# A change to a kernel

A Trainium2 kernel in raw Bass. Each change is traced through the code before it is run; then its result is given, and at the end why.

## The inputs

From the reference program:

~~~python
D_MODEL = 1024
BATCH = 1
SEQ = 512
DEPTH = 2
DEC_BATCH = 1
DEC_SEQ = 512
PAST_LEN = 128
N_MIXERS = 2
RMS_EPS = 1e-6
NEG_BIG = -1e30
A_GROUPS = ((128, 1), (512, 4), (2048, 16))
A_HEADS = 8
A_HEAD_DIM = 128
A_GROUP_WIDTH = A_HEADS * A_HEAD_DIM
A_BRANCH = A_GROUP_WIDTH
A_IN = len(A_GROUPS) * 3 * A_GROUP_WIDTH + A_BRANCH
ALIBI_MAX_EXP = 8.0
B_HEADS = 16
B_NOPE = 64
B_ROPE = 32
B_V = 64
B_Q_LORA = 384
B_KV_LORA = 256
B_BRANCH = B_HEADS * B_V
B_IN = B_Q_LORA + B_KV_LORA + B_ROPE + B_BRANCH
ROPE_THETA = 10000.0
Q_BLOCK = 128
kernel_name = "hybrid_dilated_mla_encoder"
_drawn_inputs = setup_inputs
def setup_inputs(seed: int = 0) -> dict:
    key = jax.random.key(seed)
    ks = jax.random.split(key, 13)
    n_a = (DEPTH + 1) // 2
    n_b = DEPTH // 2
    f32 = jnp.float32
    def nrm(k, shape, scale):
        return jax.random.normal(k, shape, f32) * scale
    return {
        "x_prompt": nrm(ks[0], (BATCH, SEQ, D_MODEL), 1.0),
        "x_sample": nrm(ks[1], (DEC_BATCH, DEC_SEQ, D_MODEL), 1.0),
        "norm_g": 1.0 + nrm(ks[2], (DEPTH, D_MODEL), 0.01),
        "a_w_in": nrm(ks[3], (n_a, D_MODEL, A_IN), D_MODEL ** -0.5),
        "a_w_out": nrm(ks[4], (n_a, A_BRANCH, D_MODEL), A_BRANCH ** -0.5),
        "b_w_in": nrm(ks[5], (n_b, D_MODEL, B_IN), D_MODEL ** -0.5),
        "b_q_norm_g": 1.0 + nrm(ks[6], (n_b, B_Q_LORA), 0.01),
        "b_w_q_up": nrm(ks[7], (n_b, B_Q_LORA, B_HEADS * (B_NOPE + B_ROPE)), B_Q_LORA ** -0.5),
        "b_kv_norm_g": 1.0 + nrm(ks[8], (n_b, B_KV_LORA), 0.01),
        "b_w_kv_up": nrm(ks[9], (n_b, B_KV_LORA, B_HEADS * (B_NOPE + B_V)), B_KV_LORA ** -0.5),
        "b_w_out": nrm(ks[10], (n_b, B_BRANCH, D_MODEL), B_BRANCH ** -0.5),
        "final_norm_g": 1.0 + nrm(ks[11], (D_MODEL,), 0.01),
    }
def setup_inputs(seed=0):
    import zlib
    import numpy as np
    out = dict(_drawn_inputs(seed))
    spreads = {}
    factors = {'norm_g': 8.0, 'b_q_norm_g': 8.0, 'b_kv_norm_g': 8.0, 'final_norm_g': 5.65}
    for name, (base, spread) in spreads.items():
        noise = np.random.default_rng([zlib.crc32(name.encode()), seed]).standard_normal(out[name].shape)
        drawn = base * np.exp(spread * noise) if base else spread * noise
        out[name] = __import__('jax').numpy.asarray(drawn.astype(out[name].dtype))
    for name, factor in factors.items():
        out[name] = (out[name] * factor).astype(out[name].dtype)
    return out
~~~

## The kernel

This version passes the check below. Parts that the changes do not touch are left out, as marked.

~~~python
from contextlib import ExitStack
import concourse.bass as bass
from concourse import mybir
F32 = mybir.dt.float32
F32R = mybir.dt.float32r
ALU = mybir.AluOpType
ACT = mybir.ActivationFunctionType
AX = mybir.AxisListType
P = 128
D = 1024
KT = D // P
S = 512
NB = 2
QT = S // P
NT = NB * QT
HALF = D // 2
RMS_EPS = 1e-6
A_HEADS = 8
A_DIM = 128
A_SCALE = float(A_DIM) ** -0.5
HI, LO = 0, 1
# ... lines 22 to 28 left out
LOW = {w: n for n, w in enumerate(("a11", "s2", "a12", "s3", "s1", "a22", "s4"))}
# ... lines 30 to 33 left out
QUARTER = {"a11": (0, 0), "a12": (0, 1), "a21": (1, 0), "a22": (1, 1)}
# ... lines 35 to 38 left out
KH = KT // 2
# ... lines 40 to 93 left out
def pair_steps(r, order):
# ... lines 95 to 97 left out
    own = {
# ... lines 99 to 118 left out
for k_first in range(KH):
    FIRST_PAIR += [("scale", k_first), ("turn_tokens", 1, k_first)]
    FIRST_PAIR += [("rows", "t2", k_first - 1)] if k_first else [("lo", 0, "a12")]
FIRST_PAIR += [("rows", "t2", KH - 1), ("snap", 0), ("hi", 0, "s2"), ("lo", 0, "s2"), ("hi", 0, "s3"), ("hi", 0, "s1"),
               ("hi", 0, "a22"), ("load", 1, "a11"), ("product", 0, "p2")]
FIRST_PAIR += turn_tokens(2) + [("lo", 0, "s3"), ("lo", 0, "s1")] + [("rows", "t1", j) for j in range(QT)]
FIRST_PAIR += [("load", 1, "a12"), ("hi", 1, "a11"), ("product", 0, "p6")]
FIRST_PAIR += turn_tokens(3) + [("rows", "t4", j) for j in range(QT)] + [
# ... lines 127 to 130 left out
                                ("hi", 1, "a12"), ("hi", 1, "s1"), ("hi", 1, "s2"), ("lo", 1, "a11"), ("product", 0, "p4")]
FIRST_PAIR += turn_tokens(6) + [("sum", 0, "c21"), ("take", 0, "c21"), ("hi", 1, "a22"), ("product", 0, "p3"),
                                ("sum", 0, "c12"), ("mix", 1, "s4"), ("lo", 1, "s2"), ("lo", 1, "a12"), ("take", 0, "c12")]
# ... lines 134 to 141 stand in the diff
             "p7": [("fetch", 3), ("half", 0), ("group", 0)], "p5": [("fetch", 4), ("half", 1), ("group", 1)],
             "p4": [("fetch", 5)], "p3": []}
    out = []
    for s in pair_steps(NPAIR - 1, PRODUCTS):
        if s[0] == "product" and out:
            out += after[out_p]
        if s[0] == "product":
            out_p = s[2]
        if not (s[0] in ("load", "mix", "hi", "lo") and s[1] == NPAIR):
            out += [s]
# ... lines 152 to 160 stand in the diff
TAIL += [("part", t, 2) for t in FIVE]
for t_tail in range(2 * NT):
    if t_tail > 4:
        TAIL += [("part", t_tail, u) for u in range(3)]
    TAIL += [("part", t_tail, 3), ("rest", t_tail)]
    if t_tail % 2:
# ... lines 167 to 172 stand in the diff
assert [s for s in HEAD if s in TURNERS_A] == TURNERS_A
assert [s for s in TAIL if s in TURNERS_A] == TURNERS_A[:9]
TOKEN_TURNS = 28
# ... lines 176 to 206 left out
def stage_a(nc, io, X, after, ident, minus_half, x_loaded, x_at):
    with ExitStack() as ctx:
        def sb(name, shape, dt=F32):
            return ctx.enter_context(nc.sbuf_tensor(name, shape, dt))
        def sem(name):
            return ctx.enter_context(nc.semaphore(name))
        at = {"X": x_at}
        for name, size in (("hT", 7 * 2 * KH * S * 4), ("store", 2 * (3 * NB * S + 2 * S) * 4), ("w_low", 7 * KH * P * 4)):
            at[name] = -(-nc.sbuf_base // 32) * 32
            sb(f"{name}_place", [P, size // 4])
        def over(name, at, shape, dt):
# ... lines 218 to 223 stand in the diff
        vT = sb("vT", [P, S])
        gate = sb("gate", [P, NB, S])
        bias = sb("bias", [P, 8 * P])
# ... lines 227 to 232 left out
        rstd = sb("rstd", [P, NT])
# ... lines 234 to 261 left out
        rstd_ready = sem("rstd_ready")
# ... lines 263 to 265 left out
        raw_loaded = {q: sem(f"raw_loaded_{q}") for q in QUARTER}
        bias_loaded = sem("bias_loaded")
        mixed = sem("mixed")
        w_hi = {q: sem(f"w_hi_{q}") for q in LOW}
        w_split = {q: sem(f"w_split_{q}") for q in LOW}
# ... lines 271 to 278 left out
        turned = sem("turned")
# ... lines 280 to 294 left out
        group_loaded = [sem(f"group_loaded{i}") for i in range(len(GROUPS))]
        group_hi = sem("group_hi")
        group_split = [sem(f"group_split{i}") for i in range(2)]
        own_hi = sem("own_hi")
        own_split = sem("own_split")
# ... lines 300 to 305 stand in the diff
            if w == "a22":
                return w_late[:, :]
            return w_low[:, LOW["s2" if w == "a21" else w], :]
        def rows(half, b, j):
            return X[:, b * QT + j, half * HALF:(half + 1) * HALF]
        def raw_of(h, r, w):
            if is_first(h) and r == 0 and w in ("a11", "a12"):
                return part3[:, :] if w == "a11" else part2[:, :]
            return raw(w)
        def tokens(part, o, k):
            return hT[TOKENS.index(o)][:, part, k * S:(k + 1) * S]
        def group(u, part, width=KH * S):
# ... lines 318 to 334 left out
        def _(sp):
            def load(h, r, q):
                m, half = QUARTER[q]
                if not (is_first(h) and r == 0):
                    if q == "a22":
                        sp.wait_ge(w_split["a22"], pair_no(h, r))
# ... lines 341 to 346 left out
                sp.dma_start(raw_of(h, r, q), src.rearrange("o p c -> (o p) c")).then_inc(raw_loaded[q], 16)
            def fetch(u):
# ... lines 349 to 365 left out
            def body(h, steps):
                for s in steps:
# ... lines 368 to 374 left out
                    elif s[0] == "gated":
                        b = s[1]
                        sp.wait_ge(y_ready, h * 2 - 1 + b)
                        dst = io["y_heads"][bass.ds(h - 1, 1), b].rearrange("o p c -> (o p) c")
                        sp.dma_start(dst, gate[:, b, :]).then_inc(y_stored, 16)
            load(0, 0, "a11")
            sp.dma_start(g_row, io["norm_g"][0].partition_broadcast(P)).then_inc(g_loaded, 16)
            for i in range(QT, NT):
                load_rows(sp, io, X, x_loaded, i)
# ... lines 384 to 391 left out
            body(A_HEADS, TAIL[:TAIL.index(("part", 0, 0))])
            sp.wait_ge(sum_taken, A_HEADS * SUMS_OF_HEAD)
            for i in range(QT):
                load_rows(sp, io, X, x_loaded, i)
# ... lines 396 to 401 stand in the diff
                cols = slice(b * QT, (b + 1) * QT)
                pool.wait_ge(mean_ready, b + 1)
                pool.tensor_tensor(rstd[:, cols], ms[:, cols], minus_half[:, cols], ALU.pow).then_inc(rstd_ready, 1)
            def mix(w):
                if w == "s3":
                    pool.wait_ge(raw_loaded["a11"], 16)
                    pool.wait_ge(raw_loaded["a21"], 16)
                elif w == "s1":
                    pool.wait_ge(raw_loaded["a22"], 16)
                elif w == "s4":
                    pool.wait_ge(raw_loaded["a12"], 16)
# ... lines 413 to 415 left out
                pool.tensor_tensor(raw(w), raw_of(0, 0, one), raw_of(0, 0, two), op).then_inc(mixed, 1)
            def split(h, r, w):
                pool.wait_ge(w_hi[w], pair_no(h, r) + 1)
                if w == "s1":
                    pool.wait_ge(mixed, 4 * pair_no(h, r) + 3)
                pool.tensor_tensor(weight(LO, w), raw(w), weight(HI, w), ALU.subtract).then_inc(w_split[w], 1)
            def split_group(u):
                width = group_width(u)
                pool.wait_ge(group_hi, GROUPS_SPLIT.index(u) + 1)
                pool.tensor_tensor(group(u, LO, width), group_raw(u, width), group(u, HI, width),
                                   ALU.subtract).then_inc(group_split[0], 1)
            def take(h, r, c):
# ... lines 428 to 434 left out
                pool.tensor_tensor(lo, src, hi, ALU.subtract).then_inc(qk_lo, 1)
            def body(h, steps):
                for s in steps:
                    if s[0:2] == ("rows", "t4"):
                        j = s[2]
                        pool.wait_ge(row_sum, 2 * QT)
                        pool.tensor_tensor(row_sums[:, 3, j, :], rows(1, 0, j), row_sums[:, 0, j, :],
                                           ALU.subtract).then_inc(row_diff, 1)
# ... lines 443 to 446 left out
                    elif s[0] == "gate":
                        e, g = gate_e[:, s[1], :], gate[:, s[1], :]
                        pool.wait_ge(chained, h * len(CHAIN) + CHAIN.index(f"gate{s[1]}b") + 1)
                        pool.tensor_tensor(g, g, e, ALU.mult).then_inc(gate_ready, 1)
# ... lines 451 to 458 left out
            for j in range(QT):
                pool.wait_ge(rows_scaled, 2 * QT + j + 1)
                pool.tensor_tensor(row_sums[:, 1, j, :], rows(1, 1, j), rows(0, 1, j), ALU.subtract).then_inc(row_diff, 1)
# ... lines 462 to 468 left out
            pool.tensor_tensor(after["rstd"][:, 0:QT], after["ms"][:, 0:QT], minus_half[:, 0:QT],
                               ALU.pow).then_inc(rstd_ready, 1)
            pool.wait_ge(rstd_ready, NB + 1)
        @block.scalar
        def _(act):
            def square(i):
                act.wait_ge(x_loaded[i], 16)
                act.activation(store_raw[:, i * D:(i + 1) * D], X[:, i, :], ACT.Square, accum_out=ss[:, i:i + 1]).then_inc(squared, 1)
            def turn_tokens(n, k):
                at = n * KH + k
                act.wait_ge(turned, at + 1)
                act.activation(tokens(HI, TURNED_FIRST[n], k), norm_ps[at % 4][:, :], ACT.Copy).then_inc(turn_hi, 1)
            def split(h, r, w):
                n = pair_no(h, r)
                if w in QUARTER:
                    act.wait_ge(raw_loaded[w], 16 * (n + 1))
# ... lines 485 to 490 left out
                act.activation(weight(HI, w), raw_of(h, r, w), ACT.Copy).then_inc(w_hi[w], 1)
            def snap(h, r):
                act.wait_ge(product_done, product_no(h, r, "p1") + 1)
                if r == 0 and not is_first(h):
                    act.wait_ge(turned, turn_no(h - 1, ("v_turn", 1, 0)) + 1)
# ... lines 496 to 499 left out
                act.activation(part1[:, :], x_ps[:, :], ACT.Copy).then_inc(snapped, 1)
# ... lines 501 to 505 left out
            def first_output(h, r):
                act.wait_ge(product_done, product_no(h, r, "p2") + 1)
                ps = x_ps[:, :]
                if r < 3:
# ... lines 510 to 516 left out
                    act.activation(dst, ps, ACT.Copy).then_inc(qk_hi, 1)
# ... lines 518 to 551 left out
            def weigh_probs(h, b):
                act.wait_ge(scattered, h + 1)
                for g in range(2):
                    for t in range(QT):
                        scale = wt_blk[:, b, t:t + 1] if g == 0 else wt[:, 1, b, t:t + 1]
# ... lines 557 to 564 left out
            def turn(h, s, dst):
                act.wait_ge(turned, turn_no(h, s) + 1)
                act.activation(dst, turn_ps[turn_slot(s)][:, :], ACT.Copy).then_inc(turn_hi, 1)
# ... lines 568 to 625 left out
        def _(dve):
# ... lines 627 to 630 left out
            def scale(i, cols):
                dve.scalar_tensor_tensor(X[:, i, cols], X[:, i, cols], rstd[:, i:i + 1], g_row[:, cols], ALU.mult,
                                         ALU.mult).then_inc(rows_scaled, 1)
# ... lines 634 to 716 left out
            def edge_scores(rows, slot):
                for i, t in enumerate((0, QT - 1)):
                    half = rows[:, t, i * P:(i + 1) * P].rearrange("p (s j w) -> p s j w", s=2, j=QT)
# ... lines 720 to 728 left out
            def block_scores(h, n):
# ... lines 730 to 733 left out
                rows = prob[:, 0, b]
# ... lines 735 to 756 left out
            def maxima(h, g, b):
# ... lines 758 to 760 left out
                dve.tensor_scalar(negmax[:, g, b, :], st, -A_SCALE, None, ALU.mult).then_inc(negmax_ready, 1)
# ... lines 762 to 767 left out
            def joint_softmax(h):
# ... lines 769 to 771 left out
                dve.tensor_tensor(fac[:, 1], st_dil[:, :, :, 0], joint[:], ALU.subtract).then_inc(fac_in, 1)
# ... lines 773 to 778 left out
                dve.tensor_tensor(wt[:, 1], fac[:, 1], den[:, 1], ALU.mult).then_inc(weights_ready, 1)
            def turn(h, s, dst, hi):
                dve.wait_ge(turn_hi, turn_no(h, s) + 1)
                dve.tensor_tensor(dst, turn_ps[turn_slot(s)][:, :], hi, ALU.subtract).then_inc(turn_taken, 1)
            def split_group(u):
                width = group_width(u)
                dve.wait_ge(group_hi, GROUPS_SPLIT.index(u) + 1)
                dve.tensor_tensor(group(u, LO, width), group_raw(u, width), group(u, HI, width),
                                  ALU.subtract).then_inc(group_split[1], 1)
            def body(h, steps):
                for s in steps:
                    if s[0] == "turn_tokens":
                        turn_tokens(s[1], s[2])
                    elif s[0] == "scale":
                        if s[1] == 0:
                            dve.wait_ge(rstd_ready, 2)
# ... lines 795 to 824 left out
                    elif s[0] == "turn":
                        turn(h, s, pT[LO][:, s[2] % 2, :], pT[HI][:, s[2] % 2, :])
                    elif s[0] == "gated":
# ... lines 828 to 830 left out
                        dve.tensor_tensor(gate[:, b, :], o_ps[:, :], gate[:, b, :], ALU.mult).then_inc(y_ready, 1)
                    elif s[0] == "own":
                        b = s[1]
                        dve.wait_ge(own_hi, b + 1)
                        dve.tensor_tensor(out_rows(LO, A_HEADS - 1, b), gate[:, b, :], out_rows(HI, A_HEADS - 1, b),
                                          ALU.subtract).then_inc(own_split, 1)
                    elif s[0] == "rest":
                        t = s[1]
                        i, half = divmod(t, 2)
                        cols = slice(half * HALF, (half + 1) * HALF)
                        dve.wait_ge(out_done, t + 1)
# ... lines 842 to 847 stand in the diff
                                          ALU.add).then_inc(mean_ready, 1)
            rate(0)
            dve.wait_ge(rstd_ready, 1)
            dve.wait_ge(g_loaded, 16)
            for half in range(2):
                for i in range(QT):
                    scale(i, slice(half * HALF, (half + 1) * HALF))
# ... lines 855 to 860 left out
            body(A_HEADS, TAIL)
        @block.tensor
        def _(pe):
            def turn_tokens(n, k):
# ... lines 865 to 883 left out
                ins.then_inc(turned, 1)
            def product(h, r, p):
# ... lines 886 to 888 left out
                pe.wait_ge(w_split[w], n + 1)
# ... lines 890 to 919 left out
            def turn(h, s, tiles):
                at = turn_no(h, s)
                pe.wait_ge(turn_taken, at - 1)
                for i, tile in enumerate(tiles):
                    ins = pe.transpose(turn_ps[turn_slot(s)][:, i * P:(i + 1) * P], tile, ident[:, :])
                ins.then_inc(turned, 1)
# ... lines 926 to 1006 left out
            def output(t, heads):
                i, half = divmod(t, 2)
                b, j = divmod(i, QT)
                for h in heads:
# ... lines 1011 to 1016 left out
                    if h == 0 and t >= 5:
                        pe.wait_ge(out_taken, t - 4)
# ... lines 1019 to 1022 left out
                if heads[-1] == A_HEADS - 1:
                    ins.then_inc(out_done, 1)
# ... lines 1025 to 1046 left out
            body(A_HEADS, TAIL)
B_HEADS = 16
B_PAIRS = B_HEADS // 2
B_NOPE, B_ROPE, B_V = 64, 32, 64
B_QK = B_NOPE + B_ROPE
B_SCALE = float(B_QK) ** -0.5
CQ, CKV = 384, 256
KQ, KKV = CQ // P, CKV // P
GATES = (3, 4, 5, 6, 0, 1, 2, 7)
def stage_b_in(nc, io, X, after, ident, minus_half, keep):
    cT, kT, gateT = keep["cT"], keep["kT"], keep["gateT"]
    with ExitStack() as ctx:
        def sb(name, shape, dt=F32):
            return ctx.enter_context(nc.sbuf_tensor(name, shape, dt))
        def sem(name):
            return ctx.enter_context(nc.semaphore(name))
# ... lines 1063 to 1072 stand in the diff
        rope_tab = sb("rope_tab", [P, 2, QT, B_ROPE // 2])
        key_rope = scratch[:, 7 * D:8 * D].rearrange("p (i c) -> p i c", i=NT)
        spare = raw[:, KT * (CKV + B_ROPE):]
        rot = spare[:, 0:4 * QT * B_ROPE // 2].rearrange("p (m j c) -> p m j c", m=4, j=QT)
        kr_raw = spare[:, 4 * QT * B_ROPE // 2:4 * QT * B_ROPE // 2 + NT * B_ROPE].rearrange("p (i c) -> p i c", i=NT)
        ss, ms, rstd = after["ss"], after["ms"], after["rstd"]
# ... lines 1079 to 1083 left out
        raw_loaded = sem("b_raw_loaded")
        mean_ready = sem("b_mean_ready")
        rstd_ready = sem("b_rstd_ready")
        x_scaled = sem("b_x_scaled")
        turned = sem("b_turned")
        turn_hi = sem("b_turn_hi")
        turn_taken = sem("b_turn_taken")
        w_hi = sem("b_w_hi")
        w_split = sem("b_w_split")
# ... lines 1093 to 1110 left out
        ktiles = (KQ, KKV)
        TQ, TKV = NORM_TURNS, NORM_TURNS + NB * KQ
        TR = TKV + NB * KKV
        gate_at = (KT * widths[1], 0)
        first_q = slice(KT * P, KT * P + KQ * 2 * P)
        first_kv = slice(KT * P + KQ * 2 * P, KT * P + (KQ + KKV) * 2 * P)
# ... lines 1117 to 1121 left out
        def latent(c, i):
            wide, j = (CQ, CKV)[c], i % QT
            if i < QT:
                return early[:, j * wide:(j + 1) * wide]
            at = c * QT * CQ + j * wide
            return scratch[:, at:at + wide]
# ... lines 1128 to 1134 stand in the diff
            def load_gate(n):
                sp.dma_start(gateT[:, n, :], io["b_w_gate"][n]).then_inc(graw_loaded[n], 16)
            sp.wait_ge(w_split, KT)
            sp.dma_start(raw[:, 0:KT * widths[1]], io["b_w_ckv"]).then_inc(raw_loaded, 16)
            sp.wait_ge(turned, NORM_TURNS)
            load_gate(3)
            sp.dma_start(keep["raw_kv"][:, :], io["b_w_kv"][0]).then_inc(next_loaded, 16)
            sp.dma_start(keep["raw_q"][:, :], io["b_w_q"][0]).then_inc(next_loaded, 16)
            sp.wait_ge(w_split, 2 * KT)
# ... lines 1144 to 1147 left out
            sp.wait_ge(turned, TR)
            for n in range(3):
                load_gate(n)
            sp.wait_ge(turned, TR + NB)
            load_gate(7)
            sp.dma_start(table[:, :], io["rope_dim"]).then_inc(table_loaded, 16)
            sp.wait_ge(next_loaded, 32)
        @block.gpsimd
        def _(pool):
            cols = slice(QT, 2 * QT)
            pool.wait_ge(mean_ready, 1)
            pool.tensor_tensor(rstd[:, cols], ms[:, cols], minus_half[:, cols], ALU.pow).then_inc(rstd_ready, 1)
            pool.memset(key_rope, 0.0).then_inc(zeroed, 1)
            pool.wait_ge(zeroed, 1)
# ... lines 1162 to 1168 stand in the diff
                pool.tensor_tensor(stat[:, 2, c, i:i + 1], stat[:, 1, c, i:i + 1], minus_half[:, 0:1],
                                   ALU.pow).then_inc(lat_rstd, 1)
            for g in range(2, KT):
                pool.wait_ge(g_hi, g + 1)
                pool.tensor_tensor(gw_all(LO, g), gateT[:, GATES[g], :], gw_all(HI, g),
                                   ALU.subtract).then_inc(g_split_next, 1)
                if g == 4:
                    for n, (raw_first, cols) in enumerate(((keep["raw_q"], first_q), (keep["raw_kv"], first_kv))):
                        pool.wait_ge(first_hi, n + 1)
                        pool.tensor_tensor(w[LO][:, cols], raw_first[:, :], w[HI][:, cols],
                                           ALU.subtract).then_inc(first_split, 1)
            part = rope[B_NOPE:B_QK]
            pool.wait_ge(rope_parts, 1)
            pool.tensor_tensor(part[:, 0], part[:, 0], part[:, 1], ALU.add).then_inc(rope_sum, 1)
            pool.wait_ge(rope_sum, 1)
# ... lines 1184 to 1192 stand in the diff
                    act.activation(dst, turn_ps[n % 4][:, :], ACT.Copy).then_inc(turn_hi, 1)
                else:
                    act.activation(dst, turn_ps[n % 4][:, :], ACT.Copy, scale=scale).then_inc(turn_hi, 1)
            def norm_turn(b, k):
                turn(b * KT + k, hT[HI][:, k, b * S:(b + 1) * S], g_col[:, k:k + 1])
            def square(c, i):
                n = c * NT + i
                act.wait_ge(lat_done, n + 1)
                cols = (CQ, CKV)[c]
                act.activation(latent(c, i), proj_ps[n % 4][:, 0:cols], ACT.Square,
                               accum_out=stat[:, 0, c, i:i + 1]).then_inc(lat_squared, 1)
            def latent_turn(c, b, k):
                turn((TQ, TKV)[c] + b * ktiles[c] + k, cT[c][HI][:, k, b * S:(b + 1) * S],
                     (gq_col, gkv_col)[c][:, k:k + 1])
            def split_gate(g):
# ... lines 1208 to 1212 left out
                act.activation(gw_all(HI, g), gateT[:, GATES[g], :], ACT.Copy).then_inc(g_hi, 1)
# ... lines 1214 to 1242 left out
            for b in range(NB):
                n = TR + b
                act.wait_ge(turned, n + 1)
                for par in range(2):
                    ins = act.activation(kT[HI][B_NOPE:B_QK, par, b, :], turn_ps[n % 4][B_NOPE:B_QK, :], ACT.Copy)
                ins.then_inc(turn_hi, 1)
            for n in range(KT):
                for b in range(NB):
                    act.wait_ge(gate_done, 2 * n + b + 1)
                    act.activation(gateT[:, GATES[n], b * S:(b + 1) * S], proj_ps[(2 * n + b) % 4][:, :], ACT.Exp,
                                   scale=-1.0).then_inc(gate_exp, 1)
                if n + 2 < KT:
                    split_gate(n + 2)
                if n == 2:
                    act.wait_ge(next_loaded, 32)
                    act.activation(w[HI][:, first_q], keep["raw_q"][:, :], ACT.Copy).then_inc(first_hi, 1)
                    act.activation(w[HI][:, first_kv], keep["raw_kv"][:, :], ACT.Copy).then_inc(first_hi, 1)
        @block.vector
        def _(dve):
            def rate(b):
                cols = slice(b * QT, (b + 1) * QT)
# ... lines 1264 to 1274 stand in the diff
                dve.wait_ge(w_hi, c * KT + k + 1)
                dve.tensor_tensor(w[LO][:, cols], raw[:, cols], w[HI][:, cols], ALU.subtract).then_inc(w_split, 1)
            def turn(n, hi, lo, scale):
                dve.wait_ge(turn_hi, n + 1)
                dve.scalar_tensor_tensor(lo, turn_ps[n % 4][:, :], scale, hi, ALU.mult,
                                         ALU.subtract).then_inc(turn_taken, 1)
            def norm_turn(b, k):
                cols = slice(b * S, (b + 1) * S)
                turn(b * KT + k, hT[HI][:, k, cols], hT[LO][:, k, cols], g_col[:, k:k + 1])
            def normalize(c, i):
                n, cols = c * NT + i, (CQ, CKV)[c]
                dve.wait_ge(lat_squared, n + 1)
                dve.tensor_scalar(stat[:, 1, c, i:i + 1], stat[:, 0, c, i:i + 1], 1.0 / cols, RMS_EPS,
                                  ALU.mult, ALU.add).then_inc(lat_mean, 1)
# ... lines 1289 to 1291 left out
                dve.tensor_scalar(latent(c, i), proj_ps[n % 4][:, 0:cols], stat[:, 2, c, i:i + 1],
                                  None, ALU.mult).then_inc(lat_taken, 1)
            def latent_turn(c, b, k):
                tok = slice(b * S, (b + 1) * S)
                turn((TQ, TKV)[c] + b * ktiles[c] + k, cT[c][HI][:, k, tok], cT[c][LO][:, k, tok],
                     (gq_col, gkv_col)[c][:, k:k + 1])
            def split_gate(g):
# ... lines 1299 to 1306 stand in the diff
            dve.wait_ge(rstd_ready, 1)
            scale(1, 0)
            scale(1, 1)
            normalize(0, 0)
# ... lines 1311 to 1318 left out
            dve.wait_ge(w_split, KT)
# ... lines 1320 to 1322 left out
            for k in range(KQ):
# ... lines 1324 to 1331 left out
            half = B_ROPE // 2
            for b in range(NB):
# ... lines 1334 to 1344 left out
                dve.tensor_tensor(dst[:, :, B_NOPE + half:B_QK], rot[:, 2], rot[:, 3], ALU.add).then_inc(rope_done, 1)
# ... lines 1346 to 1357 left out
            for n in range(KT):
                for b in range(NB):
# ... lines 1360 to 1366 left out
                    dve.tensor_tensor(g, proj_ps[m % 4][:, :], g, ALU.mult).then_inc(gate_taken, 1)
            dve.wait_ge(table_loaded, 16)
            dve.wait_ge(ring_done, 1)
            dve.tensor_tensor(rope[B_NOPE:B_QK, 0, :], turn_ps[0][B_NOPE:B_QK, :], table[B_NOPE:B_QK, :], ALU.mult)
            dve.tensor_tensor(rope[B_NOPE:B_QK, 1, :], turn_ps[0][B_QK:P, :], table[B_QK:P, :],
                              ALU.mult).then_inc(rope_parts, 1)
        @block.tensor
        def _(pe):
            def turn(n, tiles):
                if n >= 4:
                    pe.wait_ge(turn_taken, n - 3)
                for j, tile in enumerate(tiles):
# ... lines 1379 to 1387 stand in the diff
                    pe.wait_ge(lat_taken, n - 3)
                for k in range(KT):
                    if c == 0 and i % QT == 0:
                        pe.wait_ge(turn_taken, i // QT * KT + k + 1)
                    pe.wait_ge(w_split, c * KT + k + 1)
# ... lines 1393 to 1542 left out
        before = len(range(slot, len(first), banks)) - len(each) // banks + n // banks
# ... lines 1544 to 1547 left out
def stage_b_heads(nc, io, X, ident, minus_half, keep):
    cT, kT, gateT = keep["cT"], keep["kT"], keep["gateT"]
    with ExitStack() as ctx:
        def sb(name, shape, dt=F32):
            return ctx.enter_context(nc.sbuf_tensor(name, shape, dt))
        def sem(name):
            return ctx.enter_context(nc.semaphore(name))
        qT = [sb(f"qT{s}", [P, 2, NB, S], F32R) for s in "hl"]
# ... lines 1556 to 1558 left out
        pT = [sb(f"pTb{s}", [P, 2, S], F32R) for s in "hl"]
        o_low = sb("o_low", [P, S])
        y = sb("yb", [P, NB, S])
        yT = [sb(f"yTb{s}", [P, NB, S], F32R) for s in "hl"]
# ... lines 1563 to 1566 left out
        wq = [sb(f"wq{s}", [P, KQ * 2 * P], F32R) for s in "hl"]
        wkv = [sb(f"wkv{s}", [P, KKV * 2 * P], F32R) for s in "hl"]
        wo = [sb(f"wo{s}", [P, D], F32R) for s in "hl"]
# ... lines 1570 to 1572 left out
        ss, ms, rstd = sb("ssf", [P, NT]), sb("msf", [P, NT]), sb("rstdf", [P, NT])
# ... lines 1574 to 1586 left out
        turned, turn_hi, turn_taken = sem("turnedb"), sem("turnb_hi"), sem("turnb_taken")
# ... lines 1588 to 1590 left out
        rstd_ready, row_ready, stored = sem("f_rstd_ready"), sem("f_row_ready"), sem("f_stored")
# ... lines 1592 to 1604 left out
        def _(sp):
# ... lines 1606 to 1609 left out
            def body(p, steps):
                for s in steps:
# ... lines 1612 to 1616 left out
                    if s[0] == "split_out":
                        half = s[1]
# ... lines 1619 to 1633 left out
        def _(pool):
# ... lines 1635 to 1638 left out
            def body(p, steps):
                first = isinstance(p, int) and p == 0
                for s in steps:
# ... lines 1642 to 1655 left out
                    elif s[0] == "rope":
                        hd, b = s[1:]
                        n = unit(p, 2 * hd + b)
                        rows = slice(B_NOPE, B_QK)
# ... lines 1660 to 1673 left out
                    elif s[0] == "fold" and not by_vector(p, s[1]):
                        n = unit(p, s[1])
                        hd, b = UNITS[s[1] % 4]
                        rows = slice(hd * B_V, (hd + 1) * B_V)
# ... lines 1678 to 1682 left out
                    elif s[0] == "y" and not by_vector(p, s[1]):
                        n = unit(p, s[1])
                        hd, b = UNITS[s[1] % 4]
                        rows = slice(hd * B_V, (hd + 1) * B_V)
# ... lines 1687 to 1698 left out
        def _(act):
# ... lines 1700 to 1703 left out
            def body(p, steps):
                for s in steps:
# ... lines 1706 to 1728 left out
                    elif s[0] == "q_up":
                        hd, b = s[1:]
                        act.wait_ge(ring_done, n + 1)
                        act.activation(qT[HI][0:B_NOPE, hd, b, :], ps[0:B_NOPE, :], ACT.Copy,
                                       scale=B_SCALE).then_inc(q_hi, 1)
# ... lines 1734 to 1765 left out
                    elif s[0] == "fold":
                        N = unit(p, s[1])
                        hd, b = UNITS[s[1] % 4]
                        rows = slice(hd * B_V, (hd + 1) * B_V)
                        act.wait_ge(o_done, N + 1)
                        act.activation(o_low[0:B_V, :], o_ps[B_V:2 * B_V, :], ACT.Copy).then_inc(o_copied, 1)
                    elif s[0] == "y":
                        N = unit(p, s[1])
                        hd, b = UNITS[s[1] % 4]
                        rows = slice(hd * B_V, (hd + 1) * B_V)
# ... lines 1776 to 1790 left out
        def _(dve):
            def body(p, steps):
                for s in steps:
# ... lines 1794 to 1845 left out
                    elif s[0] == "fold":
                        N = unit(p, s[1])
                        hd, b = UNITS[s[1] % 4]
                        rows = slice(hd * B_V, (hd + 1) * B_V)
# ... lines 1850 to 1857 left out
                    elif s[0] == "y" and by_vector(p, s[1]):
                        N = unit(p, s[1])
                        hd, b = UNITS[s[1] % 4]
                        rows = slice(hd * B_V, (hd + 1) * B_V)
# ... lines 1862 to 1866 left out
                    elif s[0] in ("out", "own"):
                        half, i = divmod(s[1], NT)
# ... lines 1869 to 1885 left out
        def _(pe):
# ... lines 1887 to 1890 left out
            def body(p, steps):
                first = isinstance(p, int) and p == 0
                for s in steps:
# ... lines 1894 to 1943 left out
                    elif s[0] == "turn":
# ... lines 1945 to 1953 left out
                        ins.then_inc(turned, 1)
                    elif s[0] == "v_turn":
# ... lines 1956 to 1963 left out
                        ins.then_inc(turned, 1)
# ... lines 1965 to 1976 left out
                    elif s[0] in ("out", "own"):
                        half, i = divmod(s[1], NT)
# ... lines 1979 to 1982 left out
                        if i == 0:
                            pe.wait_ge(o_w_split, 2 * at - 1 + half)
# ... lines 1985 to 1989 left out
def load_rows(sp, io, X, x_loaded, i):
    b, j = divmod(i, QT)
    src = io[("x_prompt", "x_sample")[b]][0].rearrange("(u j) d -> u j d", j=QT)
    sp.dma_start(X[:, i, :], src[:, j, :]).then_inc(x_loaded[i], 16)
# ... lines 1994 to 2007 left out
def build(nc, io):
    with ExitStack() as ctx:
        x_at = -(-nc.sbuf_base // 32) * 32
        X = ctx.enter_context(nc.sbuf_tensor("X", [P, NT, D], F32))
        ident = ctx.enter_context(nc.sbuf_tensor("ident", [P, P], F32))
        minus_half = ctx.enter_context(nc.sbuf_tensor("minus_half", [P, NT], F32))
        after = {n: ctx.enter_context(nc.sbuf_tensor(f"row_{n}", [P, NT], F32)) for n in ("ss", "ms", "rstd")}
        x_loaded = [ctx.enter_context(nc.semaphore(f"x_loaded{i}")) for i in range(NT)]
        io["y_heads"] = nc.dram_tensor("y_heads", (A_HEADS, NB, P, S), F32, kind="Internal").ap()
        constants(nc, io, X, ident, minus_half, x_loaded)
        stage_a(nc, io, X, after, ident, minus_half, x_loaded, x_at)
        with ExitStack() as inner:
# ... lines 2020 to 2028 stand in the diff
                "rope_sum": inner.enter_context(nc.semaphore("rope_sum")),
                "rope_table": sb("rope_table", [P, 3 * S], F32),
                "raw_kv": sb("raw_kv", [P, KKV * 2 * P], F32),
                "raw_q": sb("raw_q", [P, KQ * 2 * P], F32),
            }
            stage_b_in(nc, io, X, after, ident, minus_half, keep)
            stage_b_heads(nc, io, X, ident, minus_half, keep)
def _alibi():
    import numpy as np
    slopes = (2.0 ** (-8.0 * np.arange(1, 25) / 24)).astype(np.float32).reshape(3, A_HEADS).astype(np.float64)
    grid = np.arange(S).reshape(P, QT).T.reshape(-1)
# ... lines 2040 to 2070 left out
def kernel(**inputs):
# ... lines 2072 to 2107 left out
    io = {n: nc.dram_tensor(n, a.shape, F32, kind="ExternalInput").ap() for n, a in arrays.items()}
    for n in ("y_prompt", "y_sample"):
        io[n] = nc.dram_tensor(n, (1, S, D), F32, kind="ExternalOutput").ap()
# ... lines 2111 to 2113 left out
~~~

## The check

Each version is built for the chip and then run in the instruction-level simulator with its race detector on. The run must end, and the outputs must be finite and agree with the reference within bounds. A version can fail by a data race, a semaphore race, a deadlock, NaN or inf, wrong values, a read of memory that it has not written, or a refusal by the build. The simulator fills memory that was never written with NaN and refuses most reads of bytes that still belong to an earlier tile. The race detector takes semaphore waits and drains, with what follows from them, as order. Queue order serves between TensorE's matmuls and transposes, except in the row-tile case below; on another engine it does not order a compute instruction's write after an earlier compute instruction's read, whatever the distance. It also counts as data races, when nothing orders them, two engines on one PSUM bank and 32-partition quadrant, reads included; two matmuls from different row tiles of one tiling mode into one bank and quadrant; and two Pool instructions in which different Q7 cores both read or both write the same 16 partitions, the cores being counted from each operand's start partition. A wait on an engine's compute instruction covers its earlier compute instructions. Most reads of SBUF or PSUM bytes last written under another tensor's name are refused, padding included.

## Change 1, to the kernel above

~~~diff
--- before.py
+++ after.py
@@ -134,8 +134,8 @@
 HEAD = [s for r in range(NPAIR) for s in pair_steps(r, PRODUCTS)]
 FIRST_HEAD = FIRST_PAIR + [s for r in range(1, NPAIR) for s in pair_steps(r, PRODUCTS)
                              if s[0] not in ("late", "turn", "weigh", "gated")]
-GROUPS = (("w", 0), ("y", 0, 0), ("w", 1), ("y", 0, 1), ("w", 2), ("w", 3), ("y", 1, 0), ("y", 1, 1))
-GROUPS_SPLIT = (0, 1, 2, 3, 4, 5, 7, 6)
+GROUPS = (("w", 0), ("y", 0, 0), ("y", 0, 1), ("w", 1), ("w", 2), ("w", 3), ("y", 1, 0), ("y", 1, 1))
+GROUPS_SPLIT = (0, 1, 3, 2, 4, 5, 7, 6)
 GROUPS_BY = ((1, 3, 5, 7, 6), (0, 2, 4))
 def last_pair():
     after = {"p1": [("fetch", 0)], "p6": [("fetch", 1)], "p2": [("fetch", 2), ("fetch", 7)],
@@ -152,9 +152,9 @@
     return out + after["p3"]
 LAST_HEAD = [s for r in range(NPAIR - 1) for s in pair_steps(r, PRODUCTS) if s != ("bias",)] + last_pair()
 FIVE = range(5)
-TAIL = [("late",), ("turn", 0, 0), ("fetch", 6), ("part", 0, 0), ("weigh", 0, 0), ("turn", 0, 1), ("half", 2),
-        ("part", 1, 0), ("weigh", 0, 1), ("turn", 0, 2), ("group", 2), ("part", 2, 0), ("weigh", 0, 2), ("turn", 0, 3),
-        ("half", 3), ("part", 3, 0), ("weigh", 0, 3), ("gated", 0), ("turn", 1, 0), ("own", 0), ("group", 3), ("part", 4, 0),
+TAIL = [("late",), ("turn", 0, 0), ("fetch", 6), ("part", 0, 0), ("weigh", 0, 0), ("turn", 0, 1), ("half", 3),
+        ("part", 1, 0), ("weigh", 0, 1), ("turn", 0, 2), ("group", 3), ("part", 2, 0), ("weigh", 0, 2), ("turn", 0, 3),
+        ("half", 2), ("part", 3, 0), ("weigh", 0, 3), ("gated", 0), ("turn", 1, 0), ("own", 0), ("group", 2), ("part", 4, 0),
         ("weigh", 1, 0), ("turn", 1, 1), ("half", 4), ("part", 0, 1), ("weigh", 1, 1), ("turn", 1, 2), ("group", 4),
         ("part", 1, 1), ("weigh", 1, 2), ("turn", 1, 3), ("half", 5), ("part", 2, 1), ("weigh", 1, 3), ("gated", 1),
         ("own", 1), ("group", 5), ("part", 3, 1), ("part", 4, 1), ("half", 7), ("group", 7), ("half", 6), ("group", 6)]
@@ -167,6 +167,8 @@
         TAIL += [("square", t_tail // 2)]
     if t_tail == 9:
         TAIL += [("rate",)]
+    if 11 <= t_tail:
+        TAIL += [("scaled", t_tail - 11)] * (t_tail < 15)
 TURNERS_A = [("late",), ("turn", 0, 0), ("turn", 0, 1), ("turn", 0, 2), ("turn", 0, 3), ("turn", 1, 0), ("turn", 1, 1),
              ("turn", 1, 2), ("turn", 1, 3), ("v_turn", 2, 0), ("v_turn", 2, 1), ("v_turn", 0, 0), ("v_turn", 1, 1),
              ("v_turn", 1, 0)]
@@ -218,6 +220,7 @@
             return nc.alloc_sbuf_tensor_at(name, shape, dt, offset=at)
         hT = [over(f"hT_{o}", at["hT"] + n * 4 * KH * S * 2, [P, 2, KH * S], F32R) for n, o in enumerate(TOKENS)]
         hT_raw = [over(f"hT_raw_{o}", at["hT"] + n * 4 * KH * S * 2, [P, 2, KH * S], F32) for n, o in enumerate(TOKENS)]
+        after["rows"], after["weights"] = (t[:].rearrange("p a c -> p (a c)") for t in hT_raw[1:3])
         wide = 3 * NB * S
         store, store_raw = (over(f"store{n}", at["store"], [P, 2 * (wide + 2 * S)], dt)
                             for n, dt in (("", F32R), ("_raw", F32)))
@@ -300,6 +303,7 @@
         out_done = sem("out_done")
         out_taken = sem("out_taken")
         row_squared = sem("row_squared")
+        cq_loaded = sem("cq_loaded")
         def weight(part, w):
             return low[:, LOW[w], :] if part == LO else w_high[:, HIGH[w], :]
         def raw(w):
@@ -396,6 +400,9 @@
             sp.wait_ge(turned, turn_no(A_HEADS, ("turn", 1, 3)) + 1)
             for i in range(QT, NT):
                 load_rows(sp, io, X, x_loaded, i)
+            sp.wait_ge(out_done, NT)
+            sp.dma_start(after["weights"][:, 0:KT * CQ], io["b_w_cq"]).then_inc(cq_loaded, 16)
+            sp.wait_ge(cq_loaded, 16)
         @block.gpsimd
         def _(pool):
             def rate(b):
@@ -842,6 +849,13 @@
                         dve.wait_ge(x_loaded[i], 32)
                         dve.tensor_tensor(X[:, i, cols], out_ps[t % 5][:, :], X[:, i, cols],
                                           ALU.add).then_inc(out_taken, 1)
+                    elif s[0] == "scaled":
+                        j = s[1]
+                        if j == 0:
+                            dve.wait_ge(rstd_ready, NB + 1)
+                            dve.wait_ge(out_taken, NT)
+                        dst = after["rows"][:, j * D:(j + 1) * D]
+                        dve.tensor_scalar(dst, X[:, j, :], after["rstd"][:, j:j + 1], None, ALU.mult)
                     elif s[0] == "rate":
                         dve.wait_ge(row_squared, QT)
                         dve.tensor_scalar(after["ms"][:, 0:QT], after["ss"][:, 0:QT], 1.0 / D, RMS_EPS, ALU.mult,
@@ -1063,10 +1077,11 @@
         hT = [sb(f"hTb{s}", [P, KT, NB * S], F32R) for s in "hl"]
         w = [sb(f"wb{s}", [P, KT * (CKV + B_ROPE) + KT * P], F32R) for s in "hl"]
         scratch = gateT[:].rearrange("p m t -> p (m t)")
-        scaled_x = scratch[:, 0:QT * D].rearrange("p (j d) -> p j d", j=QT)
+        scaled_x = [rows.rearrange("p (j d) -> p j d", j=QT) for rows in (after["rows"], scratch[:, 0:QT * D])]
         early, rope_parts, rope_sum = keep["rope_table"], keep["rope_parts"], keep["rope_sum"]
         rope, table = early[:, 0:2 * S].rearrange("p (a t) -> p a t", a=2), early[:, 2 * S:3 * S]
         raw = scratch[:, QT * D:QT * D + KT * CQ]
+        raws = (after["weights"], raw)
         g_col = sb("gb_col", [P, KT])
         gq_col = sb("gq_col", [P, KQ])
         gkv_col = sb("gkv_col", [P, KKV])
@@ -1128,7 +1143,6 @@
         block = ctx.enter_context(nc.Block())
         @block.sync
         def _(sp):
-            sp.dma_start(raw[:, :], io["b_w_cq"]).then_inc(raw_loaded, 16)
             for dst, name in ((g_col, "g1"), (gq_col, "gq"), (gkv_col, "gkv")):
                 sp.dma_start(dst[:, :], io[name]).then_inc(small_loaded, 16)
             sp.dma_start(rope_tab[:].rearrange("p a j c -> p (a j c)"), io["rope_tok"]).then_inc(small_loaded, 16)
@@ -1162,7 +1176,7 @@
             for k in range(KT):
                 cols = slice(k * CQ, (k + 1) * CQ)
                 pool.wait_ge(w_hi, k + 1)
-                pool.tensor_tensor(w[LO][:, cols], raw[:, cols], w[HI][:, cols], ALU.subtract).then_inc(w_split, 1)
+                pool.tensor_tensor(w[LO][:, cols], raws[0][:, cols], w[HI][:, cols], ALU.subtract).then_inc(w_split, 1)
             for n in range(2 * NT):
                 c, i = divmod(n, NT)
                 pool.wait_ge(lat_mean, n + 1)
@@ -1184,9 +1198,10 @@
         @block.scalar
         def _(act):
             def split_w(c, k):
-                act.wait_ge(raw_loaded, 16 * (c + 1))
+                if c:
+                    act.wait_ge(raw_loaded, 16)
                 cols = slice(k * widths[c], (k + 1) * widths[c])
-                act.activation(w[HI][:, cols], raw[:, cols], ACT.Copy).then_inc(w_hi, 1)
+                act.activation(w[HI][:, cols], raws[c][:, cols], ACT.Copy).then_inc(w_hi, 1)
             def turn(n, dst, scale=None):
                 act.wait_ge(turned, n + 1)
                 if scale is None:
@@ -1264,11 +1279,10 @@
                 dve.tensor_scalar(ms[:, cols], ss[:, cols], 1.0 / D, RMS_EPS, ALU.mult, ALU.add).then_inc(mean_ready, 1)
             def scale(b, c):
                 cols = slice(c * HALF, (c + 1) * HALF)
-                if b:
-                    dve.wait_ge(turned, (c + 1) * KT // 2)
+                dve.wait_ge(turned, (c + 1) * KT // 2)
                 for j in range(QT):
                     i = b * QT + j
-                    ins = dve.tensor_scalar(scaled_x[:, j, cols], X[:, i, cols], rstd[:, i:i + 1], None, ALU.mult)
+                    ins = dve.tensor_scalar(scaled_x[b][:, j, cols], X[:, i, cols], rstd[:, i:i + 1], None, ALU.mult)
                 ins.then_inc(x_scaled, 1)
             def split_w(c, k):
                 cols = slice(k * widths[c], (k + 1) * widths[c])
@@ -1299,8 +1313,6 @@
                 dve.wait_ge(g_hi, g + 1)
                 dve.tensor_tensor(gw_all(LO, g), gateT[:, GATES[g], :], gw_all(HI, g), ALU.subtract).then_inc(g_split, 1)
             rate(1)
-            scale(0, 0)
-            scale(0, 1)
             dve.wait_ge(small_loaded, 64)
             for k in range(KT):
                 norm_turn(0, k)
@@ -1379,9 +1391,10 @@
                     ins = pe.transpose(turn_ps[n % 4][:, j * P:(j + 1) * P], tile, ident[:, :])
                 ins.then_inc(turned, 1)
             def norm_turns(b, c):
-                pe.wait_ge(x_scaled, 2 * b + c + 1)
+                if b:
+                    pe.wait_ge(x_scaled, c + 1)
                 for k in range(c * KT // 2, (c + 1) * KT // 2):
-                    turn(b * KT + k, [scaled_x[:, j, k * P:(k + 1) * P] for j in range(QT)])
+                    turn(b * KT + k, [scaled_x[b][:, j, k * P:(k + 1) * P] for j in range(QT)])
             def latent_rows(c, i):
                 n = c * NT + i
                 if n >= 4:
@@ -2020,9 +2033,9 @@
             def sb(name, shape, dt):
                 return inner.enter_context(nc.sbuf_tensor(name, shape, dt))
             keep = {
-                "cT": [[sb(f"c{n}T{s}", [P, kt, NB * S], F32R) for s in "hl"] for n, kt in (("q", KQ), ("kv", KKV))],
                 "kT": [sb(f"kT{s}", [P, 2, NB, S], F32R) for s in "hl"],
                 "gateT": sb("gateT", [P, B_PAIRS, NB * S], F32),
+                "cT": [[sb(f"c{n}T{s}", [P, kt, NB * S], F32R) for s in "hl"] for n, kt in (("q", KQ), ("kv", KKV))],
                 "bank": [inner.enter_context(nc.psum_tensor(f"bankB{i}", [P, S], F32)) for i in range(8)],
                 "ring_done": inner.enter_context(nc.semaphore("ring_done")),
                 "rope_parts": inner.enter_context(nc.semaphore("rope_parts")),
~~~

### Trace

1. The diff in order.
   - `GROUPS` swaps entries 2 and 3: `("y",0,1)` becomes 2, `("w",1)` becomes 3. `GROUPS_SPLIT` becomes (0,1,3,2,4,5,7,6).
   - `TAIL` swaps 2 and 3 in `half` and `group`, and adds `("scaled", 0..3)`.
   - `after["rows"]` and `after["weights"]` are views of `hT_raw[1]` and `hT_raw[2]`.
   - New semaphore `cq_loaded`; SP loads `b_w_cq` at the end of stage A.
   - DVE `scaled` writes the normalized rows of batch 0.
   - `scaled_x` and `raws` become pairs. The stage B load of cq and `scale(0, *)` are removed. `raw_loaded` and `x_scaled` counts drop.
   - `keep` is reordered: kT, gateT, cT.

2. Group order. ACT raises `group_hi` at `group` steps. `last_pair` gives groups 0, 1; TAIL gives 3, 2, 4, 5, 7, 6. This equals `GROUPS_SPLIT`, so `GROUPS_SPLIT.index(u) + 1` is 3 for u=3 and 4 for u=2. `GROUPS_BY` gives Pool 1,3,5,7,6 and DVE 0,2,4, still the order of the `group` steps. w1 keeps its time slot and moves to Pool; y(0,1) keeps its slot after `("own", 0)` and moves to DVE. The counts agree.

3. Could a consumer run before its group? `("part", 0, 1)` comes after `("group", 3)` and `("group", 2)`. The `("part", t, 2)` steps come later still. The PE waits (1011 to 1016) and `group`, `out_rows` (318 to 334) are left out, so whether they look up `GROUPS` cannot be read. No printed line of a consumer hard-codes 2 or 3 for a group.

4. Fetch time. `("fetch", 2)` follows p2 in the last pair and now loads y(0,1), which needs the stored output of head 6; before, that was fetch 3 after p7. Could its wait precede the `gated` stores on SP? `TURNERS_A` puts all eight `turn` steps before every `v_turn` of the head, and the gating step follows the weighing of those turns. That points to pairs earlier than the last, but `pair_steps` and the wait in `fetch` are left out. Nothing printed shows a cycle.

5. Sizes. Each `hT_raw` tile is 2 * 2048 floats, 16384 bytes. `rows` needs 4 * 1024 = 4096 floats and fits exactly. `weights` needs 8 * 384 = 3072 of 4096. `CQ` is a module constant defined before the call. `("scaled", t_tail - 11)` is added for t_tail 11, 12, 13, 14, so j = 0..3, each once.

6. What did `hT[1]` and `hT[2]` hold? The swap puts y(0,0) and y(0,1) at indices 1 and 2, both used only by batch 0, if group u lies in tile u. That mapping is left out. Batch 0 outputs are t = 0..7. `("rest", 11)` precedes `("scaled", 0)`, and its `dve.wait_ge(out_done, t + 1)` is 12, so the matmuls of t ≤ 7 have finished. The PE in turn waited on the splits, which followed the ACT copies and the loads. The write to `rows` is ordered behind all of them.

7. `sp.wait_ge(out_done, NT)` is 8: t = 0..7 complete, since `rest` runs in t order and the parts of t=5..7 precede their rest. The DMA into `hT_raw[2]` then follows the last reader of y(0,1), the own head included. PE waits on nothing from this DMA, so there is no cycle. `sp.wait_ge(cq_loaded, 16)` is the full count, as the Trainium skill's DMA page requires for landed data.

8. Inputs of `scaled`. `X[:, j, :]` for j = 0..3 is written by rests 0..7; `dve.wait_ge(out_taken, NT)` covers these same-engine writes. `rstd` comes from Pool: `dve.wait_ge(rstd_ready, NB + 1)` is 3, two from `rate` and one from the pow at the tail. That pow needs the mean from `("rate",)` at t_tail 9, issued by DVE before `scaled`. The mean needs squares 0..3, listed after rests 1, 3, 5, 7. Pool's group splits also precede this. No circular wait appears.

9. Operand rules: `tensor_scalar` takes fp32 SBUF input, a `[P,1]` fp32 scalar and an fp32 SBUF output. Legal on VectorE. Pool, ACT and PE receive the step name `scaled`; the printed bodies are if/elif chains, and `rate` is already a name they do not act on.

10. Crossing into stage B. The `scaled` instructions have no increment, and PE reads them under `if b:` with no wait for b = 0. Is the last write ordered? After `("scaled", 3)` at t_tail 14, DVE issues rest 15, which increments `out_taken` to 16. Line 167 lists `("square", 7)` after it, and ACT must wait for that value to read row 7, although its line is left out. A wait on an engine's compute instruction covers its earlier compute instructions, so ACT's arrival at the block's end follows the `scaled` writes. Stage A's end was already relied on for order across engines: the removed `scale(0, 0)` read Pool's `rstd` with no wait in stage B, Pool having waited before leaving. The same shape holds here through ACT.

11. Aliasing in stage B. `hT_place` is the first allocation of stage A at the base. `keep` starts at the same base: kT takes 2 * 8192 = 16384 bytes, gateT 32768. So gateT covers base+16384 to base+49152, exactly `hT_raw[1]` and `hT_raw[2]`. `rows` equals `scratch[:, 0:4096]`, and `weights` starts where `raw` starts, float 4096. Without the reorder cT would lie on them. cT now starts at base+49152, beyond both, and the total of the three is unchanged.

12. Names. PE reads `scaled_x[0]` through `hT_raw[1]`, written under that name; ACT and Pool read `raws[0]` through `hT_raw[2]`, written under that name by the DMA. The first gateT write is Pool's memset of `key_rope`, floats 7168 to 8191. `weights` ends at 4096 + 3072 = 7168. They touch but do not overlap.

13. Overwrites. `scale(1, 0)` waits `turned` 4 and writes columns 0..511 of the four rows; transposes k = 0..3 read exactly those columns. `scale(1, 1)` waits 8 for k = 4..7. The ckv load waits `w_split` KT; Pool's split k waited `w_hi` k+1, so both ACT's and Pool's reads of `weights` are finished. Users of `spare` come later in the c=1 phase, behind `dve.wait_ge(w_split, KT)`.

14. Counts. `raw_loaded` now has one printed load, 16, and ACT waits 16 for c=1. `x_scaled` has two increments and PE waits c + 1 = 1, 2. The `small_loaded` loads stay at four, 64. A further waiter in left-out lines cannot be excluded, but the printed ones agree.

15. Stage B start. PE transposes at once; from n=4 it waits `turn_taken` n-3. DVE runs `rate(1)`, waits for the small loads, then takes `norm_turn(0, k)` after ACT. DVE reaches `scale(1, 0)` after these, with `turned` already able to be 8. It does not deadlock on the printed lines.

16. Weighing. The counts, regions and names close. The riskiest new access is PE's unwaited read of `after["rows"]` in stage B, closed by ACT's listed `("square", 7)` after rest 15 and the end of the block. What remains open is the left-out group mapping, the fetch wait and the destination of ACT's tail squares; no printed line shows a fault there. The forecast is a pass.

Verdict before the run: it passes the check (chance of passing: 82 in 100).

### Result

The version passed the check.

## Why change 1 passed

A near version read memory that it had not written, or went out of bounds:

~~~text
RuntimeError: Attempt to read data for sbuf tensor gateT (id: 56) accessed memory that's potentially conflicting with
  - hT_raw_b21_87 (line 220, 
~~~

From that version to this one:

~~~diff
--- before.py
+++ after.py
@@ -221,4 +221,5 @@
         hT = [over(f"hT_{o}", at["hT"] + n * 4 * KH * S * 2, [P, 2, KH * S], F32R) for n, o in enumerate(TOKENS)]
         hT_raw = [over(f"hT_raw_{o}", at["hT"] + n * 4 * KH * S * 2, [P, 2, KH * S], F32) for n, o in enumerate(TOKENS)]
+        after["rows"], after["weights"] = (t[:].rearrange("p a c -> p (a c)") for t in hT_raw[1:3])
         wide = 3 * NB * S
         store, store_raw = (over(f"store{n}", at["store"], [P, 2 * (wide + 2 * S)], dt)
@@ -401,5 +402,5 @@
                 load_rows(sp, io, X, x_loaded, i)
             sp.wait_ge(out_done, NT)
-            sp.dma_start(hT_raw[2][:].rearrange("p a c -> p (a c)")[:, 0:KT * CQ], io["b_w_cq"]).then_inc(cq_loaded, 16)
+            sp.dma_start(after["weights"][:, 0:KT * CQ], io["b_w_cq"]).then_inc(cq_loaded, 16)
             sp.wait_ge(cq_loaded, 16)
         @block.gpsimd
@@ -854,5 +855,5 @@
                             dve.wait_ge(rstd_ready, NB + 1)
                             dve.wait_ge(out_taken, NT)
-                        dst = hT_raw[1][:].rearrange("p a c -> p (a c)")[:, j * D:(j + 1) * D]
+                        dst = after["rows"][:, j * D:(j + 1) * D]
                         dve.tensor_scalar(dst, X[:, j, :], after["rstd"][:, j:j + 1], None, ALU.mult)
                     elif s[0] == "rate":
@@ -1077,8 +1078,9 @@
         w = [sb(f"wb{s}", [P, KT * (CKV + B_ROPE) + KT * P], F32R) for s in "hl"]
         scratch = gateT[:].rearrange("p m t -> p (m t)")
-        scaled_x = scratch[:, 0:QT * D].rearrange("p (j d) -> p j d", j=QT)
+        scaled_x = [rows.rearrange("p (j d) -> p j d", j=QT) for rows in (after["rows"], scratch[:, 0:QT * D])]
         early, rope_parts, rope_sum = keep["rope_table"], keep["rope_parts"], keep["rope_sum"]
         rope, table = early[:, 0:2 * S].rearrange("p (a t) -> p a t", a=2), early[:, 2 * S:3 * S]
         raw = scratch[:, QT * D:QT * D + KT * CQ]
+        raws = (after["weights"], raw)
         g_col = sb("gb_col", [P, KT])
         gq_col = sb("gq_col", [P, KQ])
@@ -1175,5 +1177,5 @@
                 cols = slice(k * CQ, (k + 1) * CQ)
                 pool.wait_ge(w_hi, k + 1)
-                pool.tensor_tensor(w[LO][:, cols], raw[:, cols], w[HI][:, cols], ALU.subtract).then_inc(w_split, 1)
+                pool.tensor_tensor(w[LO][:, cols], raws[0][:, cols], w[HI][:, cols], ALU.subtract).then_inc(w_split, 1)
             for n in range(2 * NT):
                 c, i = divmod(n, NT)
@@ -1200,5 +1202,5 @@
                     act.wait_ge(raw_loaded, 16)
                 cols = slice(k * widths[c], (k + 1) * widths[c])
-                act.activation(w[HI][:, cols], raw[:, cols], ACT.Copy).then_inc(w_hi, 1)
+                act.activation(w[HI][:, cols], raws[c][:, cols], ACT.Copy).then_inc(w_hi, 1)
             def turn(n, dst, scale=None):
                 act.wait_ge(turned, n + 1)
@@ -1281,5 +1283,5 @@
                 for j in range(QT):
                     i = b * QT + j
-                    ins = dve.tensor_scalar(scaled_x[:, j, cols], X[:, i, cols], rstd[:, i:i + 1], None, ALU.mult)
+                    ins = dve.tensor_scalar(scaled_x[b][:, j, cols], X[:, i, cols], rstd[:, i:i + 1], None, ALU.mult)
                 ins.then_inc(x_scaled, 1)
             def split_w(c, k):
@@ -1393,5 +1395,5 @@
                     pe.wait_ge(x_scaled, c + 1)
                 for k in range(c * KT // 2, (c + 1) * KT // 2):
-                    turn(b * KT + k, [scaled_x[:, j, k * P:(k + 1) * P] for j in range(QT)])
+                    turn(b * KT + k, [scaled_x[b][:, j, k * P:(k + 1) * P] for j in range(QT)])
             def latent_rows(c, i):
                 n = c * NT + i
~~~

The riskiest point is that stage B reads bytes last written in stage A. `hT_raw[1:3]` spans 16384 to 49152 bytes above the base. With `kT` (16384 bytes) before it and `cT` moved behind, `gateT` (32768 bytes) has exactly that span. The addresses therefore agree, but the names do not. The check's rule decides: most reads of bytes last written under another tensor's name are refused.

The near version had the same layout and still wrote through `hT_raw[1]` and `hT_raw[2]`. Stage B read them through `scratch`, a view of `gateT`. Its message names a read of `gateT` against `hT_raw_b21_87`.

The passing version hands over `after["rows"]` and `after["weights"]`. PE reads `scaled_x[0]`, and ACT and Pool read `raws[0]`, all under the writers' names. Batch 1 is written and read through `scratch`, and `ckv` through `raw`, both under `gateT`.

Order also holds. The cq load is waited for with `sp.wait_ge(cq_loaded, 16)`. The unincremented `scaled` writes precede rest 15, whose `out_taken` increment likely gates ACT's `("square", 7)`, though that wait is not printed. Overwrites wait for `turned` 4 and 8, and for `w_split` at `KT`.

On a chip. No chip run of this version is shown, and a pass in the simulator leaves that open.

The trace in hindsight. The forecast was right. Step 12 decided it: the first reads in stage B go through `hT_raw[1]` and `hT_raw[2]`, the names that wrote the bytes. Step 11 gave the matching spans. Recounted: 4096 floats for the rows, 3072 for the weights, `key_rope` from float 7168, `raw_loaded` 16, `x_scaled` 2, `small_loaded` 64. Steps 3, 4 and 6 rested on left-out lines for the group mapping and the wait in `fetch`, and step 10 on ACT's unseen wait for `out_taken`. The pass settles these for the simulator. Step 16 ranked PE's unwaited read as riskiest and named the names only as closed, not as a risk, though the near run shows that the naming is what breaks.

To carry over. When a producer moves into an earlier stage and its buffer is overlaid on a later stage's tensor, check, besides the order, two things for each first read: that nothing in the later stage overwrites its bytes before it, and that the read uses the name the bytes were written under until they are rewritten under the new one, since most reads under another name are refused.
